# A change to a kernel

A Trainium2 kernel in Tile for eight cores. Each change is traced through the code before it is run; then its result is given, and at the end why.

## The inputs

From the reference program:

~~~python
D_MODEL = 1024
BATCH = 1
SEQ = 256
DEPTH = 2
D_MIX = D_MODEL
D_MLSTM = D_MIX // 2
D_SB = D_MIX - D_MLSTM
H_MLSTM = 4
DH_MLSTM = D_MLSTM // H_MLSTM
H_SB = 8
DH_SB = D_SB // H_SB
CONV_K = 4
MLSTM_CHUNK = 64
SB_BLOCK = 128
P_IN = 4 * D_MLSTM + 2 * H_MLSTM + 3 * D_SB
D_FF_DENSE = 2752
N_EXPERTS = 8
TOP_K = 2
D_FF_EXPERT = 3584
N_DENSE_LAYERS = (DEPTH + 1) // 2
N_MOE_LAYERS = DEPTH // 2
EPS = 1e-6
M_INIT = -1e30
kernel_name = 'hybrid_mlstm_stickbreak_moe'
_drawn_inputs = setup_float32
def setup_float32(seed: int = 0) -> dict:
    key = jax.random.key(0)
    ks = jax.random.split(key, 20)
    f32 = jnp.float32
    nrm = lambda k, shape, fan_in: jax.random.normal(k, shape, f32) * (fan_in ** -0.5)
    return {
        'x': jax.random.normal(ks[0], (BATCH, SEQ, D_MODEL), f32),
        'norm_mix_g': 1.0 + 0.02 * jax.random.normal(ks[1], (DEPTH, D_MODEL), f32),
        'w_in': nrm(ks[2], (DEPTH, D_MODEL, P_IN), D_MODEL),
        'b_igate': 0.1 * jax.random.normal(ks[3], (DEPTH, H_MLSTM), f32),
        'b_fgate': 3.0 + 3.0 * jax.random.uniform(ks[4], (DEPTH, H_MLSTM), f32),
        'conv_w': nrm(ks[5], (DEPTH, CONV_K, 2 * D_MLSTM), CONV_K),
        'conv_b': 0.02 * jax.random.normal(ks[6], (DEPTH, 2 * D_MLSTM), f32),
        'g_mlstm': 1.0 + 0.02 * jax.random.normal(ks[7], (DEPTH, D_MLSTM), f32),
        'g_sb': 1.0 + 0.02 * jax.random.normal(ks[8], (DEPTH, D_SB), f32),
        'w_out': nrm(ks[9], (DEPTH, D_MIX, D_MODEL), D_MIX),
        'norm_ffn_g': 1.0 + 0.02 * jax.random.normal(ks[10], (DEPTH, D_MODEL), f32),
        'ffn_w_gate': nrm(ks[11], (N_DENSE_LAYERS, D_MODEL, D_FF_DENSE), D_MODEL),
        'ffn_w_up': nrm(ks[12], (N_DENSE_LAYERS, D_MODEL, D_FF_DENSE), D_MODEL),
        'ffn_w_down': nrm(ks[13], (N_DENSE_LAYERS, D_FF_DENSE, D_MODEL), D_FF_DENSE),
        'w_router': nrm(ks[14], (N_MOE_LAYERS, D_MODEL, N_EXPERTS), D_MODEL),
        'moe_w_gate': nrm(ks[15], (N_MOE_LAYERS, N_EXPERTS, D_MODEL, D_FF_EXPERT), D_MODEL),
        'moe_w_up': nrm(ks[16], (N_MOE_LAYERS, N_EXPERTS, D_MODEL, D_FF_EXPERT), D_MODEL),
        'moe_w_down': nrm(ks[17], (N_MOE_LAYERS, N_EXPERTS, D_FF_EXPERT, D_MODEL), D_FF_EXPERT),
        'norm_final_g': 1.0 + 0.02 * jax.random.normal(ks[18], (D_MODEL,), f32),
    }
def setup_float32(seed=0):
    import zlib
    import numpy as np
    out = dict(_drawn_inputs(seed))
    spreads = {}
    factors = {'b_igate': 38.205,
     'conv_b': 3.439,
     'g_mlstm': 2.902,
     'norm_final_g': 8.381,
     'g_sb': 3.972,
     'norm_ffn_g': 3.289}
    for name, (base, spread) in spreads.items():
        noise = np.random.default_rng([zlib.crc32(name.encode()), seed]).standard_normal(out[name].shape)
        drawn = base * np.exp(spread * noise) if base else spread * noise
        out[name] = __import__('jax').numpy.asarray(drawn.astype(out[name].dtype))
    for name, factor in factors.items():
        out[name] = (out[name] * factor).astype(out[name].dtype)
    return out
def setup_inputs():
    return {k: jnp.asarray(v).astype(jnp.bfloat16) for k, v in setup_float32(0).items()}
~~~

## The kernel

This version passes the check below.

~~~python
import math
from concourse import bass, mybir
from concourse.masks import make_identity
from concourse.kernels.custom_comms.mesh import tile_mesh_allgather_device, tile_mesh_alltoall_device
G = [list(range(8))]
C3 = ("core_a", "core_b", "hbm")
AF = mybir.ActivationFunctionType
ALU = mybir.AluOpType
BF = mybir.dt.bfloat16
F32 = mybir.dt.float32
EPS = 1e-6
SILU = "silu_and_others"
LNEXP = "natural_log_exp_and_others"
NEG = -1e30
NW = 704
FFT = [(0, 128), (128, 128), (256, 88)]
SLOTS = 128
MINW = 104
def input_shard_spec():
    return {
        "w_out": (None, None, C3),
        "ffn_w_gate": (None, None, C3),
        "ffn_w_up": (None, None, C3),
        "ffn_w_down": (None, C3, None),
        "moe_w_gate": (None, C3, None, None),
        "moe_w_up": (None, C3, None, None),
        "moe_w_down": (None, C3, None, None),
    }
def kernel(tc, ins, outs):
    nc = tc.nc
    V, S, PE, GP = nc.vector, nc.scalar, nc.tensor, nc.gpsimd
    out = outs[0]
    pools = [
        tc.sbuf_pool(name="persist", bufs=1),
        tc.sbuf_pool(name="work", bufs=1),
        tc.psum_pool(name="psum", bufs=1),
    ]
    P, W, PSP = [p.__enter__() for p in pools]
    def ps(shape=(128, 512), dt=F32, tag="ps", bufs=4):
        return PSP.tile(list(shape), dt, name="ps", tag=tag, bufs=bufs)
    cnt = [0]
    def wt(shape, dt, name, bufs=1):
        return W.tile(list(shape), dt, name=name, tag=name, bufs=bufs)
    def allgather(o, i, pat="R p f -> S p R f"):
        tile_mesh_allgather_device(tc, o, i, pat, replica_groups=G)
    manual = tc.manual_schedule(engines={mybir.EngineType.PE, mybir.EngineType.Activation, mybir.EngineType.DVE})
    manual.__enter__()
    def gather2(*items):
        with tc.collective(replica_groups=G, shared_outs=[o for o, _, _ in items], sems=len(items)) as cc:
            for sem, (o, i, pat) in zip(cc.sems, items):
                cc.remote_dma_broadcast_einops(o, i, remote_sem=sem, repeat=pat)
            for sem, (o, i, pat) in zip(cc.sems, items):
                cc.wait_inc(sem, 16, acquire=[o])
    def gate(d, g, why="pace"):
        tc.add_manual_dep(
            d.ins, g.ins.name, mybir.DependencyInfo(mybir.DependencyClass.Sync, mybir.DependencyReason.DATA), reason=why
        )
    epsc = P.tile([128, 1], F32, name="epsc")
    V.memset(epsc[:], EPS)
    lneps = P.tile([128, 1], F32, name="lneps")
    V.memset(lneps[:], math.log(EPS))
    def rsq(o, i, eps=True):
        if eps:
            S.activation(o, i, AF.Ln, bias=epsc[0 : o.shape[0], :])
        else:
            S.activation(o, i, AF.Ln)
        return S.activation(o, o, AF.Exp, scale=-0.5)
    def tt(o, a, b, op):
        V.tensor_tensor(o, a, b, op)
    spid = nc.sync.partition_id()
    vpid = nc.vector.partition_id()
    wide = P.tile([128, 256], BF, name="wide")
    V.memset(wide[:], 0.0)
    iden = P.tile([128, 128], BF, name="iden")
    make_identity(nc, iden[:])
    blk = [None] * 7
    NB = 4
    NEXT = [0]
    def load_next(n, after=None):
        for _ in range(n):
            b, w, a = NEXT[0] // 6, NEXT[0] // 2 % 3, NEXT[0] % 2
            NEXT[0] += 1
            c = slice(512 * b, 512 * b + 512)
            if a == 0:
                if w == 0:
                    blk[b] = []
                shape = [128, 8, 512] if w < 2 else [128, 4, 1024]
                blk[b].append(P.tile(shape, BF, name="mw", tag=("mg", "mu", "md")[w], bufs=NB))
            t = blk[b][w]
            if w < 2:
                src = ins[("moe_w_gate", "moe_w_up")[w]][0, 0, :, c].rearrange("(k p) n -> p k n", p=128)
            else:
                src = ins["moe_w_down"][0, 0, c, :].rearrange("(k p) n -> p k n", p=128)
            h = t.shape[1] // 2
            d = nc.sync.dma_start(out=t[:, a * h : a * h + h], in_=src[:, a * h : a * h + h])
            if after is not None:
                gate(d, after)
    L0cm = tc.sbuf_pool(name="l0", bufs=1, side="right")
    L0 = L0cm.__enter__()
    def load_win(wi, l, eng, pid, after=None, part=None):
        w = ins["w_in"]
        def col(off, n):
            return w[l, :, bass.ds(off, n)].rearrange("(k p) n -> p k n", p=128)
        m = pid // 2
        def one(dst, off, n):
            d = eng.dma_start(out=wi[:, :, dst : dst + n], in_=col(off, n))
            if after is not None:
                gate(d, after)
        if part == 0:
            one(448, pid * 64 + 2056, 64)
            one(512, pid * 64 + 2568, 64)
            one(640, pid * 64 + 1536, 64)
            one(0, m * 128, 128)
            one(128, m * 128 + 512, 128)
            return
        if part is None:
            load_win(wi, l, eng, pid, after, 0)
        one(384, pid * 64 + 3080, 64)
        one(320, pid * 64 + 1024, 64)
        one(256, m * 256 - pid * 64 + 1088, 64)
    nc.scalar.preload_act_table_set(LNEXP)
    ifg = P.tile([128, 2, 8, 8], BF, name="ifg")
    rows0 = L0.tile([8, 128], BF, name="rows0")
    nc.sync.dma_start(out=rows0[:], in_=ins["norm_mix_g"][0, :].rearrange("(k p) -> k p", p=128))
    xt = L0.tile([128, 2, 1024], BF, name="xt", tag="xt")
    for t in range(2):
        nc.sync.dma_start(out=xt[:, t, :], in_=ins["x"][0, t * 128 : (t + 1) * 128, :])
    for l in range(1):
        nc.sync.dma_start(out=ifg[:, l], in_=ins["w_in"][l, :, 2048:2056].rearrange("(k p) n -> p k n", p=128))
    stat = L0.tile([128, 3, 1024], BF, name="stat", tag="fd")
    cwf, gf = stat[0:8, 0, :], stat[32:34]
    cbf = stat[64:65, 0:2, :].rearrange("o l (j c) -> o l j c", j=2)
    bif = L0.tile([33, 2, 4], BF, name="bif")
    nc.sync.dma_start(out=cwf, in_=ins["conv_w"].rearrange("l t c -> (l t) c"))
    nc.sync.dma_start(out=gf[:, 0, 0:512], in_=ins["g_sb"][:, :])
    nc.sync.dma_start(out=gf[:, 0, 512:1024], in_=ins["g_mlstm"][:, :])
    nc.sync.dma_start(out=gf[:, 1, :], in_=ins["norm_ffn_g"][:, :])
    nc.sync.dma_start(out=gf[:, 2, :], in_=ins["norm_mix_g"][:, :])
    nc.sync.dma_start(out=cbf, in_=ins["conv_b"].rearrange("(o l) (j c) -> o l j c", o=1, j=2))
    nc.sync.dma_start(out=bif[0:1], in_=ins["b_igate"].rearrange("(o l) h -> o l h", o=1))
    nc.sync.dma_start(out=bif[32:33], in_=ins["b_fgate"].rearrange("(o l) h -> o l h", o=1))
    rows = L0.tile([8, 5, 128], BF, name="rows")
    small = P.tile([128, 22], F32, name="small")
    smallb = P.tile([128, 2], F32, name="smallb")
    rowb = P.tile([128, 2, 2, 128], BF, name="rowb")
    GP.memset(rowb[:], 0.0)
    c_cw = [[0, 8], [4, 12]]
    c_g, c_gffn, c_gmix = 16, 18, 20
    wi0 = L0.tile([128, 8, NW], BF, name="wi0")
    wi1 = P.tile([128, 8, NW], BF, name="wi1")
    V.memset(wi0[:, :, 576:640], 0.0)
    GP.memset(wi1[:, :, 576:640], 0.0)
    load_win(wi0, 0, nc.sync, spid, part=0)
    load_win(wi0, 0, nc.sync, spid, part=1)
    for l in range(1, 2):
        nc.sync.dma_start(out=ifg[:, l], in_=ins["w_in"][l, :, 2048:2056].rearrange("(k p) n -> p k n", p=128))
    wrb = P.tile([128, 8], BF, name="wrb")
    nc.sync.dma_start(out=wrb[:], in_=ins["w_router"][0, bass.ds(spid * 128, 128), :])
    def load_gfb(after):
        gfb = M.tile([128, 256], BF, name="gfb")
        for q in range(4):
            d = nc.sync.dma_start(
                out=gfb[32 * q : 32 * q + 32, :],
                in_=ins["norm_final_g"][256 * q : 256 * q + 256].rearrange("(o f) -> o f", o=1).to_broadcast([32, 256]),
            )
            gate(d, after)
        return gfb
    def load_wout(l, pool, after=None):
        t = pool.tile([128, 8, 128], BF, name=f"wo{l}")
        for h in range(2):
            d = nc.sync.dma_start(
                out=t[64 - 64 * h : 128 - 64 * h],
                in_=ins["w_out"][l, 512 * h : 512 * h + 512, :].rearrange("(r p) n -> p r n", p=64),
            )
            if after is not None:
                gate(d, after)
        return t
    wo = [load_wout(0, L0), None]
    fg = L0.tile([128, 8, 344], BF, name="fg")
    fu = L0.tile([128, 8, 344], BF, name="fu")
    fd = L0.tile([128, 3, 1024], BF, name="fd", tag="fd")
    nc.sync.dma_start(out=fg[:], in_=ins["ffn_w_gate"][0].rearrange("(k p) n -> p k n", p=128))
    nc.sync.dma_start(out=fu[:], in_=ins["ffn_w_up"][0].rearrange("(k p) n -> p k n", p=128))
    for i, (o, n) in enumerate(FFT):
        nc.sync.dma_start(out=fd[0:n, i, :], in_=ins["ffn_w_down"][0, o : o + n, :])
    load_next(3)
    def tri(name, dt, fill_in, fill_out, pat, cm, op):
        t = P.tile([128, 128], dt, name=name)
        GP.memset(t[:], fill_in)
        GP.affine_select(out=t[:], in_=t[:], compare_op=op, fill=fill_out, base=0, pattern=[[pat, 128]], channel_multiplier=cm)
        return t
    mask_strict = tri("mask_strict", BF, 0.0, NEG, 1, -1, ALU.is_gt)
    mask_incl = tri("mask_incl", BF, 0.0, NEG, 1, -1, ALU.is_ge)
    tri_neg = tri("tri_neg", F32, -1.0, 0.0, -1, 1, ALU.is_ge)
    neg1 = P.tile([128, 128], F32, name="neg1")
    V.memset(neg1[:], -1.0)
    onef = P.tile([128, 128], F32, name="onef")
    V.memset(onef[:], 1.0)
    inv1k = P.tile([128, 128], F32, name="inv1k")
    V.memset(inv1k[:], 1.0 / 1024)
    oneb = P.tile([128, 256], BF, name="oneb")
    V.memset(oneb[:], 1.0)
    mean_s = P.tile([64, 128], BF, name="mean_s")
    V.memset(mean_s[:, 0:64], 1.0 / 64)
    V.memset(mean_s[:, 64:128], 0.0)
    mean_m = P.tile([128, 128], BF, name="mean_m")
    V.memset(mean_m[:, 0:64], 0.0)
    V.memset(mean_m[:, 64:128], 1.0 / 128)
    half1 = P.tile([128, 128], BF, name="half1")
    V.memset(half1[:], 0.0)
    V.memset(half1[0:1, 64:128], 1.0)
    d2b = P.tile([128, 256], BF, name="d2b")
    LA = P.tile([128, 256], F32, name="LA")
    RB = P.tile([128, 256], F32, name="RB")
    part = P.tile([128, 256], F32, name="part")
    for t in (d2b, LA, RB, part):
        GP.memset(t[:], 0.0)
    GP.memset(LA[32:33, :], -1.0)
    GP.memset(RB[0:1, :], 1.0)
    epsh = P.tile([128, 1], F32, name="epsh")
    V.memset(epsh[0:64], EPS)
    V.memset(epsh[64:128], 0.0)
    lno = P.tile([128, 256], F32, name="lno")
    V.memset(lno[0:64], 0.0)
    tri_pos = iota_i = selb = sel17 = fsum = None
    def late_constants():
        nonlocal tri_pos, iota_i, selb, sel17, fsum
        tri_pos = tri("tri_pos", BF, 1.0, 0.0, 1, -1, ALU.is_gt)
        iota_i = P.tile([128, 128], F32, name="iota_i")
        GP.iota(iota_i[:], pattern=[[1, 128]], base=0, channel_multiplier=0, allow_small_or_imprecise_dtypes=True)
        selm = P.tile([128, 32], F32, name="selm")
        V.tensor_reduce(selm[:, 0:16], iden[:].rearrange("p (r j) -> p j r", j=16), mybir.AxisListType.X, ALU.add)
        V.memset(selm[:, 16:32], 0.0)
        selb = P.tile([128, 2, 32], BF, name="selb")
        V.memset(selb[:], 0.0)
        for t in range(2):
            V.tensor_copy(selb[:, t, 16 * t : 16 * t + 16], selm[:, 0:16])
        sel17 = P.tile([128, 17], F32, name="sel17")
        V.tensor_copy(sel17[:, 0:16], selm[:, 0:16])
        V.tensor_copy(sel17[:, 16:17], selm[:, bass.ds(vpid, 1)])
        fsum = P.tile([128, 128], F32, name="fsum")
        for a in range(4):
            for b in range(4):
                V.tensor_scalar(
                    fsum[32 * a : 32 * a + 32, 32 * b : 32 * b + 32], iden[32 * a : 32 * a + 32, 32 * a : 32 * a + 32],
                    1.0 / 1024, None, ALU.mult,
                )
    def gate_cols(l, wi):
        for j, c in enumerate((576, 608)):
            V.tensor_copy(wi[:, :, c : c + 1], ifg[:, l, :, bass.ds(vpid // 2 + 4 * j, 1)])
    def sc(c, p0=0, p1=128):
        return small[p0:p1, c : c + 1]
    def warm(src, n=1):
        pw = ps(tag="warm", bufs=1)
        for _ in range(n):
            PE.matmul(pw[:, 0:256], lhsT=iden[:], rhs=src[:, 0:256], start=True, stop=True)
    warm(wide, 9)
    def own_slices():
        vm2 = vpid // 2
        V.tensor_copy(rows[:, 0:2, :], cwf.rearrange("p (j c) -> p j c", j=2)[:, :, bass.ds(vm2 * 128, 128)])
        V.tensor_copy(
            rows[0:2, 2, :].rearrange("p (j c) -> p j c", j=2),
            gf[:, 0, :].rearrange("p (j c) -> p j c", j=2)[:, :, bass.ds(vpid * 64, 64)],
        )
        V.tensor_copy(rows[0:2, 3:5, :], gf[:, 1:3, bass.ds(vpid * 128, 128)])
        V.tensor_copy(rowb[0:1], cbf[:, :, :, bass.ds(vm2 * 128, 128)])
        for p in (0, 32):
            V.tensor_copy(smallb[p : p + 1, :], bif[p : p + 1, :, bass.ds(vm2, 1)])
    g0 = P.tile([128, 8], F32, name="g0")
    ss = wt([128, 2], F32, "ss")
    rstd_t = wt([128, 2], F32, "rstd_t", 2)
    rstd_b = wt([128, 256], F32, "rstd_b", 2)
    sqx = L0.tile([128, 1024], BF, name="sqx", tag="act")
    xg = L0.tile([128, 8, 256], BF, name="xg", tag="xg")
    xo = L0.tile([128, 2, 128], BF, name="xo")
    hT = wt([128, 256], F32, "hT", 2)
    for t in range(2):
        S.activation(sqx[:], xt[:, t, :], AF.Square, accum_out=ss[:, t : t + 1])
    S.activation(rstd_t[:], ss[:], AF.Ln, scale=1.0 / 1024, bias=epsc[:])
    S.activation(rstd_t[:], rstd_t[:], AF.Exp, scale=-0.5)
    pt = ps((128, 256), BF)
    PE.transpose(pt[:, 0:8], rows0[:], iden[0:8, 0:8])
    V.tensor_copy(g0[:], pt[:, 0:8])
    own_slices()
    for k in range(8):
        pt = ps((128, 256), BF)
        for t in range(2):
            PE.transpose(pt[:, 128 * t : 128 * t + 128], xt[:, t, 128 * k : 128 * k + 128], iden[:])
        if k in (5, 7):
            S.activation(xg[:, k, :], pt[:], AF.Copy, scale=g0[:, k : k + 1])
        else:
            V.tensor_scalar(xg[:, k, :], pt[:], g0[:, k : k + 1], None, ALU.mult)
    gate_cols(0, wi0)
    def stats0():
        pb = ps()
        for t in range(2):
            dg = wt([128, 128], F32, "dg", 2)
            V.tensor_scalar(dg[:], iden[:], rstd_t[:, t : t + 1], None, ALU.mult)
            PE.matmul(pb[:, 128 * t : 128 * t + 128], lhsT=onef[:, 0:128], rhs=dg[:], start=True, stop=True)
        V.tensor_copy(rstd_b[:], pb[:, 0:256])
        return rstd_b, rstd_t
    def own_residual():
        V.tensor_copy(xo[:], xt[:, :, bass.ds(vpid * 128, 128)])
        pt = ps((128, 256), BF)
        for t in range(2):
            PE.transpose(pt[:, 128 * t : 128 * t + 128], xo[:, t, :], iden[:])
        V.tensor_copy(hT[:], pt[:])
    def small_columns():
        pt = ps((128, 256), BF)
        for j in range(5):
            n = 8 if j < 2 else 2
            c = 8 * j if j < 2 else 12 + 2 * j
            PE.transpose(pt[:, c : c + n], rows[0:n, j, :], iden[0:n, 0:n])
        V.tensor_copy(small[:], pt[:, 0:22])
    cdiag = [[[None] * 4 for _ in range(2)] for _ in range(2)]
    cds = [L0.tile([128, 8, 128], BF, name="cd0"), P.tile([128, 8, 128], BF, name="cd1")]
    def conv_diag(l, eng):
        for j in range(2):
            for t in range(4):
                eng.tensor_scalar(cds[l][:, j * 4 + t, :], iden[:], sc(c_cw[l][j] + t), None, ALU.mult)
                cdiag[l][j][t] = cds[l][:, j * 4 + t, :]
    rw = P.tile([128, 16], F32, name="rw")
    rwq = P.tile([128, 16], BF, name="rwq")
    def order(inst, after):
        tc.add_manual_dep(
            inst.ins, after.ins.name, mybir.DependencyInfo(mybir.DependencyClass.NoSync, mybir.DependencyReason.SCHED_ONLY),
            reason="table",
        )
        return inst
    def norm_send(h, gcol):
        hg = wt([128, 256], BF, "hg")
        V.tensor_scalar(hg[:], h[:], gcol, None, ALU.mult)
        sq = wt([128, 256], BF, "sqh")
        S.activation(sq[:], h[:], AF.Square)
        pq = ps()
        PE.matmul(pq[0:1, 0:256], lhsT=oneb[:, 0:1], rhs=sq[:], start=True, stop=True)
        sqr = wt([1, 256], F32, "sqr")
        sent = V.tensor_copy(sqr[:], pq[0:1, 0:256])
        hga = wt([128, 8, 256], BF, "gath", 2)
        gather2((hga[:], hg[:], "R p f -> S p R f"), (part[0:8, :], sqr[:], "R p f -> S (R p) f"))
        warm(hg, 15)
        def stats(need_rt=True):
            pb = ps(tag="acc", bufs=2)
            PE.matmul(pb[:, 0:256], lhsT=inv1k[:], rhs=part[:], start=True, stop=True)
            rb = wt([128, 256], F32, "rstd_b", 2)
            last = rsq(rb[:], pb[:, 0:256])
            if not need_rt:
                return rb, last
            p2 = ps(tag="acc", bufs=2)
            for t in range(2):
                PE.matmul(p2[:, t : t + 1], lhsT=part[:, 128 * t : 128 * t + 128], rhs=inv1k[:, 0:1], start=True, stop=True)
            rt = wt([128, 2], F32, "rstd_t", 2)
            rsq(rt[:], p2[:, 0:2])
            return rb, rt
        return hga, stats, sent
    def mixer(l, wi, xr, stats):
        def proj(o, c0, n):
            for k in range(8):
                m = PE.matmul(o, lhsT=wi[:, k, c0 : c0 + n], rhs=xr[:, k, :], start=(k == 0), stop=(k == 7))
            return m
        def acc(o, w, x, start=False, stop=False):
            PE.matmul(o, lhsT=w, rhs=x, start=start, stop=stop, skip_group_check=True)
        H0, H1, F = slice(0, 64), slice(64, 128), slice(32, 33)
        qn = wt([128, 2, 260], BF, "qn")
        GP.memset(qn[:, :, 0:3], 0.0)
        if l:
            gate_cols(1, wi1)
        psb = ps()
        mm = proj(psb[:, 0:256], 448, 128)
        rb, rt = stats()
        po = ps()
        proj(po[:, 0:256], 576, 128)
        sbq = wt([64, 256], BF, "sbq")
        sbk = wt([64, 256], BF, "sbk")
        V.scalar_tensor_tensor(sbq[:], psb[H0, 0:256], 0.125, rb[H0], ALU.mult, ALU.mult)
        tt(sbk[:], psb[H1, 0:256], rb[H1], ALU.mult)
        pqk = ps()
        proj(pqk[:, 0:256], 0, 128)
        oif = wt([128, 256], F32, "oif")
        tt(oif[:], po[:, 0:256], rb[:], ALU.mult)
        if l == 0:
            small_columns()
        fa = wt([33, 256], F32, "fa")
        bfc, bic = smallb[32:33, l : l + 1], smallb[0:1, l : l + 1]
        S.activation(fa[F], oif[F], AF.Abs, bias=bfc)
        S.activation(fa[F], fa[F], AF.Exp, scale=-1.0)
        S.activation(fa[F], fa[F], AF.Ln, bias=1.0)
        mn = wt([33, 256], F32, "mn")
        V.tensor_scalar(mn[F], oif[F], bfc, 0.0, ALU.add, ALU.min)
        z = ps(tag="z", bufs=1)
        acc(z[:, 0:128], iden[:], mask_strict[:], start=True)
        acc(z[:, 256:384], iden[:], mask_strict[:])
        acc(z[:, 0:256], sbk[:, 0:128], sbq[:])
        acc(z[:, 256:384], sbk[:, 128:256], sbq[:, 128:256])
        proj(pqk[:, 256:512], 128, 128)
        if l == 0:
            conv_diag(0, V)
            own_residual()
        tt(qn[:, 0, 3:259], pqk[:, 0:256], rb[:], ALU.mult)
        za = wt([128, 384], F32, "za")
        S.activation(za[:], z[:, 0:384], AF.Abs)
        S.activation(za[:], za[:], AF.Exp, scale=-1.0)
        S.activation(za[:], za[:], AF.Ln, bias=1.0)
        tt(mn[F], mn[F], fa[F], ALU.subtract)
        tt(qn[:, 1, 3:259], pqk[:, 256:512], rb[:], ALU.mult)
        pc = ps()
        for j in range(2):
            for t in range(4):
                PE.matmul(pc[:, 256 * j : 256 * j + 256], lhsT=cdiag[l][j][t], rhs=qn[:, j, t : t + 256], start=(t == 0), stop=False)
            PE.matmul(pc[:, 256 * j : 256 * j + 256], lhsT=rowb[:, l, j, :], rhs=oneb[:], start=False, stop=True)
        Fr = wt([1, 256], F32, "Fr")
        V.tensor_tensor_scan(Fr[:], mn[F], wide[F], 0.0, ALU.add, ALU.add)
        S.activation(lno[H1], oif[H1], AF.Exp, scale=-1.0)
        S.activation(lno[H1], lno[H1], AF.Ln, bias=1.0)
        sp = wt([128, 384], F32, "sp")
        V.scalar_tensor_tensor(sp[:], z[:, 0:384], 0.0, za[:], ALU.max, ALU.add)
        pv = ps()
        def values(t):
            for k in range(8):
                PE.matmul(
                    pv[:, 256 * t : 256 * t + 192], lhsT=xr[:, k, 128 * t : 128 * t + 128], rhs=wi[:, k, 256:448],
                    start=(k == 0), stop=(k == 7),
                )
        values(0)
        acc(z[:, 0:256], tri_neg[:], sp[:, 0:256])
        acc(z[:, 256:384], tri_neg[:], sp[:, 256:384])
        acc(z[:, 128:256], neg1[:], sp[:, 256:384], stop=True)
        ec = wt([128, 512], F32, "ec")
        S.activation(ec[:], pc[:], AF.Exp, scale=-1.0)
        S.activation(ec[:], ec[:], AF.Ln, bias=1.0)
        S.activation(ec[:], ec[:], AF.Exp, scale=-1.0)
        V.scalar_tensor_tensor(LA[0:1], oif[0:1], bic, Fr[:], ALU.add, ALU.subtract)
        V.tensor_tensor_scan(RB[32:33], LA[0:1], LA[0:1], -3.0e38, ALU.max, ALU.max)
        pd = ps()
        acc(pd[:, 0:128], iden[:], mask_incl[:], start=True)
        acc(pd[:, 256:384], iden[:], mask_incl[:])
        acc(pd[:, 0:256], LA[:, 0:128], RB[:])
        acc(pd[:, 256:384], LA[:, 128:256], RB[:, 128:256], stop=True)
        values(1)
        vm = wt([128, 2, 192], BF, "vm")
        aT = wt([128, 384], BF, "aT")
        S.activation(aT[:], z[:, 0:384], AF.Exp)
        wd = wt([128, 384], F32, "wd")
        S.activation(wd[:], pd[:, 0:384], AF.Exp)
        for t in range(2):
            S.activation(vm[:, t, :], pv[:, 256 * t : 256 * t + 192], AF.Copy, scale=rt[:, t : t + 1])
        qk = wt([128, 512], BF, "qk")
        tt(qk[:], pc[:], ec[:], ALU.mult)
        nm = wt([1, 256], F32, "nm")
        tt(nm[:], Fr[:], RB[32:33], ALU.add)
        em = wt([1, 256], F32, "em")
        S.activation(em[:], nm[:], AF.Exp, scale=-2.0, bias=lneps[0:1])
        pS = ps()
        PE.matmul(pS[:, 0:256], lhsT=qk[:, 256:384], rhs=qk[:, 0:256], start=True, stop=True)
        PE.matmul(pS[:, 256:384], lhsT=qk[:, 384:512], rhs=qk[:, 128:256], start=True, stop=True)
        sw = wt([128, 384], BF, "sw")
        V.scalar_tensor_tensor(sw[:], pS[:, 0:384], 128.0 ** -0.5, wd[:], ALU.mult, ALU.mult)
        pn = ps()
        pden = ps()
        PE.matmul(pden[0:1, 0:256], lhsT=oneb[:, 0:1], rhs=sw[:, 0:256], start=True, stop=False)
        PE.matmul(pden[0:1, 128:256], lhsT=oneb[:, 0:1], rhs=sw[:, 256:384], start=False, stop=True)
        pnf = ps()
        PE.matmul(pnf[:, 0:256], lhsT=vm[:, 0, 0:128], rhs=sw[:, 0:256], start=True, stop=False)
        PE.matmul(pnf[:, 128:256], lhsT=vm[:, 1, 0:128], rhs=sw[:, 256:384], start=False, stop=True)
        PE.matmul(pn[H0, 0:256], lhsT=vm[:, 0, 128:192], rhs=aT[:, 0:256], start=True, stop=False, skip_group_check=True)
        PE.matmul(pn[H0, 128:256], lhsT=vm[:, 1, 128:192], rhs=aT[:, 256:384], start=False, stop=True, skip_group_check=True)
        d2 = wt([1, 256], F32, "d2")
        S.activation(d2[:], pden[0:1, 0:256], AF.Square, scale=EPS ** 0.5)
        sqn = wt([128, 256], BF, "sqn")
        S.activation(sqn[:], pnf[:, 0:256], AF.Square)
        sqs = wt([64, 256], BF, "sqs")
        S.activation(sqs[:], pn[H0, 0:256], AF.Square)
        PE.matmul(pn[H1, 0:256], lhsT=vm[:, 0, 64:128], rhs=sw[:, 0:256], start=True, stop=False, skip_group_check=True)
        PE.matmul(pn[H1, 128:256], lhsT=vm[:, 1, 64:128], rhs=sw[:, 256:384], start=False, stop=True, skip_group_check=True)
        tt(d2b[0:1], d2[:], em[:], ALU.max)
        pm = ps()
        PE.matmul(pm[:, 0:256], lhsT=mean_s[0:64, :], rhs=sqs[:], start=True, stop=False)
        PE.matmul(pm[:, 0:256], lhsT=mean_m[:], rhs=sqn[:], start=False, stop=False)
        PE.matmul(pm[:, 0:256], lhsT=half1[:], rhs=d2b[:], start=False, stop=True)
        warm(sqn, 15)
        dd = wt([128, 256], F32, "dd")
        S.activation(dd[:], pm[:, 0:256], AF.Ln, bias=epsh[:])
        V.scalar_tensor_tensor(dd[:], dd[:], -0.5, lno[:], ALU.mult, ALU.subtract)
        S.activation(dd[:], dd[:], AF.Exp)
        mixed = wt([128, 256], BF, "mixed")
        sent = V.scalar_tensor_tensor(mixed[:], pn[:, 0:256], sc(c_g + l), dd[:], ALU.mult, ALU.mult)
        load_next(1 + l, sent)
        warm(mixed, 15)
        return mixed
    def out_proj(l, mixed, h):
        mx = wt([128, 8, 256], BF, "gath", 2)
        allgather(mx[:], mixed[:])
        po = ps()
        for r in range(8):
            PE.matmul(po[:, 0:256], lhsT=wo[l][:, r, :], rhs=mx[:, r, :], start=(r == 0), stop=(r == 7))
        warm(mx[:, 0], 7)
        hn = wt([128, 256], F32, "hT", 2)
        tt(hn[:], po[:, 0:256], h[:], ALU.add)
        return hn
    mixed = mixer(0, wi0, xg, stats0)
    late_constants()
    h = out_proj(0, mixed, hT)
    conv_diag(1, GP)
    GP.memset(rw[:], 0.0)
    GP.tensor_scalar(rw[:, 0:8], wrb[:], sc(c_gffn + 1), None, ALU.mult)
    GP.memset(rwq[:], 0.0)
    GP.memset(rwq[:, 8:9], 1.0)
    hga, stats, sent = norm_send(h, sc(c_gffn))
    load_win(wi1, 1, nc.sync, spid, sent)
    load_next(2, sent)
    act = L0.tile([128, 3, 256], BF, name="act", tag="act")
    for i, (o, n) in enumerate(FFT):
        pg = ps()
        for c0, w in ((0, fg), (256, fu)):
            for k in range(8):
                mm = PE.matmul(pg[0:n, c0 : c0 + 256], lhsT=w[:, k, o : o + n], rhs=hga[:, k, :], start=(k == 0), stop=(k == 7))
        if i == 0:
            rb, last = stats(False)
            last = order(S.preload_act_table_set(SILU), last)
        t1 = wt([128, 256], F32, "ft1", 2)
        tt(t1[0:n], pg[0:n, 0:256], rb[0:n], ALU.mult)
        last = order(S.activation(t1[0:n], t1[0:n], AF.Silu), last)
        u1 = wt([128, 256], F32, "fu1", 2)
        tt(u1[0:n], pg[0:n, 256:512], rb[0:n], ALU.mult)
        tt(act[0:n, i, :], t1[0:n], u1[0:n], ALU.mult)
    order(S.preload_act_table_set(LNEXP), last)
    snd = L0.tile([128, 8, 256], BF, name="snd", tag="xt")
    rcv = L0.tile([128, 8, 256], BF, name="rcv", tag="xg")
    pds = [ps() for _ in range(4)]
    for i, (o, n) in enumerate(FFT):
        if i == 2:
            warm(fd[:, 0], 1)
        for r in range(8):
            PE.matmul(
                pds[r // 2][:, 256 * (r % 2) : 256 * (r % 2) + 256], lhsT=fd[0:n, i, 128 * r : 128 * r + 128], rhs=act[0:n, i, :],
                start=(i == 0 and r % 2 == 0), stop=(i == 2), skip_group_check=True,
            )
    for r2 in range(4):
        o = snd[:, 2 * r2 : 2 * r2 + 2, :]
        sent = (S.copy if r2 % 2 else V.tensor_copy)(o, pds[r2][:].rearrange("p (a b) -> p a b", a=2))
    load_next(1, sent)
    warm(fd[:, 0], 20)
    tile_mesh_alltoall_device(tc, rcv[:], snd[:], replica_groups=G)
    pr = ps()
    for r in range(8):
        PE.matmul(pr[:, 0:256], lhsT=iden[:], rhs=rcv[:, r, :], start=(r == 0), stop=(r == 7))
    hn = wt([128, 256], F32, "hT", 2)
    warm(rcv[:, 0], 7)
    tt(hn[:], pr[:, 0:256], h[:], ALU.add)
    h = hn
    hga, stats, sent = norm_send(h, sc(c_gmix + 1))
    wo[1] = load_wout(1, P, sent)
    load_next(9, sent)
    L0cm.__exit__(None, None, None)
    Mcm = tc.sbuf_pool(name="moe", bufs=1, side="right")
    M = Mcm.__enter__()
    mixed = mixer(1, wi1, hga, stats)
    h = out_proj(1, mixed, h)
    def mt(shape, dt, name, bufs=1, tag=None):
        return M.tile(list(shape), dt, name=name, tag=tag or name, bufs=bufs)
    sq = mt([128, 256], BF, "sqh")
    S.activation(sq[:], h[:], AF.Square)
    hb = mt([128, 2, 256], BF, "hb")
    V.tensor_scalar(hb[:, 0, :], h[:], sc(c_gffn + 1), None, ALU.mult)
    V.tensor_copy(
        hb[:, 1, :].rearrange("p (t s i) -> p t s i", t=2, i=16), h[:].rearrange("p (s t i) -> p t s i", t=2, i=16)
    )
    pl = ps()
    PE.matmul(pl[0:16, 0:256], lhsT=rw[:], rhs=h[:], start=True, stop=False)
    PE.matmul(pl[0:16, 0:256], lhsT=rwq[:], rhs=sq[:], start=False, stop=True)
    plr = mt([16, 256], F32, "plr")
    V.tensor_copy(plr[:], pl[0:16, 0:256])
    pt = ps((128, 512), BF)
    for j in range(2):
        for t in range(2):
            PE.transpose(pt[:, 256 * j + 128 * t : 256 * j + 128 * t + 128], hb[:, j, 128 * t : 128 * t + 128], iden[:])
    ht = mt([128, 256], BF, "ht")
    last = S.copy(ht[:], pt[:, 0:256])
    lpart = mt([128, 256], F32, "lpart")
    hta = mt([128, 8, 256], BF, "hta", tag="hr")
    gather2((lpart[:], plr[:], "R p f -> S (R p) f"), (hta[:], ht[:], "R p f -> S p R f"))
    warm(hb[:, 0], 10)
    hz = mt([128, 2, 128], BF, "hz")
    V.tensor_copy(hz[:], pt[:, 256:512].rearrange("p (t f) -> p t f", t=2))
    plg = ps()
    for t in range(2):
        lastmm = PE.matmul(plg[:, 32 * t : 32 * t + 17], lhsT=lpart[:, 128 * t : 128 * t + 128], rhs=sel17[:], start=True, stop=True)
    load_next(2, last)
    gfb = load_gfb(last)
    load_next(24 - NEXT[0], last)
    lg = mt([128, 2, 32], F32, "lg")
    V.tensor_copy(lg[:, :, 0:17], plg[:, 0:64].rearrange("p (a b) -> p a b", a=2)[:, :, 0:17])
    r2t = mt([128, 2], F32, "r2t")
    S.activation(r2t[:], plg[:, 0:64].rearrange("p (a b) -> p a b", a=2)[:, :, 8], AF.Ln, scale=1.0 / 1024, bias=epsc[:])
    S.activation(r2t[:], r2t[:], AF.Exp, scale=-0.5)
    warm(hb[:, 0], 6)
    m8 = mt([128, 2, 8], F32, "m8")
    for t in range(2):
        V.max(m8[:, t, :], lg[:, t, 0:8])
    msk = mt([128, 2], F32, "msk")
    tt(msk[:], lg[:, :, 16], m8[:, :, 1], ALU.is_ge)
    mskb = mt([128, 2], BF, "mskb")
    V.tensor_copy(mskb[:], msk[:])
    pp = ps()
    PE.matmul(pp[:, 0:2], lhsT=tri_pos[:], rhs=mskb[:], start=True, stop=False, skip_group_check=True)
    PE.matmul(pp[:, 1:2], lhsT=oneb[:, 0:128], rhs=mskb[:, 0:1], start=False, stop=False, skip_group_check=True)
    for t in range(2):
        PE.matmul(pp[:, 2:3], lhsT=oneb[:, 0:128], rhs=mskb[:, t : t + 1], start=False, stop=(t == 1), skip_group_check=True)
    warm(hb[:, 0], 6)
    yt = mt([128, 2, 8, 128], BF, "yt")
    hv = hta[:].rearrange("p r (t f) -> p r t f", t=2)
    def scale_tokens(t, hf):
        o, i = yt[:, t, 4 * hf : 4 * hf + 4], hv[:, 4 * hf : 4 * hf + 4, t, :]
        if t:
            return V.tensor_scalar(o, i, r2t[:, t : t + 1], None, ALU.mult)
        return S.activation(o, i, AF.Copy, scale=r2t[:, t : t + 1])
    scale_tokens(0, 0)
    scale_tokens(1, 0)
    last = scale_tokens(0, 1)
    pos = mt([128, 3], F32, "pos")
    V.tensor_copy(pos[:], pp[:, 0:3])
    comb = mt([128, 2], F32, "comb")
    def combine():
        dl = mt([128, 2, 2], F32, "dl")
        tt(dl[:, 0, :], m8[:, :, 1], m8[:, :, 0], ALU.subtract)
        tt(dl[:, 1, :], lg[:, :, 16], m8[:, :, 0], ALU.subtract)
        for i in range(2):
            tt(dl[:, i, :], dl[:, i, :], r2t[:], ALU.mult)
        last = S.activation(dl[:], dl[:], AF.Exp)
        V.tensor_scalar(dl[:, 0, :], dl[:, 0, :], 1.0, None, ALU.add)
        V.reciprocal(dl[:, 0, :], dl[:, 0, :])
        tt(comb[:], dl[:, 1, :], dl[:, 0, :], ALU.mult)
        tt(comb[:], comb[:], msk[:], ALU.mult)
        return last
    def dispatch(ps_, ysel, first):
        Pm = mt([128, 2, 128], BF, "Pm")
        for t in range(2):
            V.tensor_scalar(Pm[:, t, :], iota_i[:], ps_[:, t : t + 1], msk[:, t : t + 1], ALU.is_equal, ALU.mult)
        if first:
            scale_tokens(1, 1)
            ci = mt([1, 2], mybir.dt.int32, "ci")
            V.tensor_copy(ci[:, 0:1], pos[0:1, 2:3])
            V.tensor_scalar(ci[:, 1:2], pos[0:1, 2:3], 1.0 * MINW, 1.0 * SLOTS, ALU.max, ALU.min)
        for q in range(2):
            pg = ps()
            for k in range(4):
                for t in range(2):
                    PE.matmul(pg[:, 128 * k : 128 * k + 128], lhsT=yt[:, t, 4 * q + k, :], rhs=Pm[:, t, :], start=(t == 0), stop=(t == 1))
            o = ysel[:, 4 * q : 4 * q + 4, :]
            i = pg[:].rearrange("p (k s) -> p k s", k=4)
            V.tensor_copy(o[:, 0:2], i[:, 0:2])
            S.copy(o[:, 2:4], i[:, 2:4])
        if first:
            width = nc.values_load(
                ci[0:1, 1:2], engines=(mybir.EngineType.PE,), min_val=MINW, max_val=SLOTS,
                skip_runtime_bounds_check_because="clamped on chip",
            )
            PE.move_shape([SHAPE], [[(1, width)]])
            return nc.values_load(
                ci[0:1, 0:1], min_val=0, max_val=256, skip_runtime_bounds_check_because="a count of 256 tokens"
            )
    def scatter_weights(ps_):
        Pc = mt([128, 2, 128], BF, "Pc")
        for t in range(2):
            V.tensor_scalar(Pc[:, t, :], iota_i[:], ps_[:, t : t + 1], comb[:, t : t + 1], ALU.is_equal, ALU.mult)
        return Pc
    def scatter_matrix(Pc, pct):
        pt = ps((128, 256), BF)
        for t in range(2):
            PE.transpose(pt[:, 128 * t : 128 * t + 128], Pc[:, t, :], iden[:])
        V.tensor_copy(pct[:].rearrange("p (t s i) -> p t s i", t=2, i=16), pt[:].rearrange("p (s t i) -> p t s i", t=2, i=16))
    SHAPE = PE.shape_register(0)
    pgs = []
    def hidden(g, u, f0, ysel, last=None, step=None):
        if step is None:
            pg = ps()
        elif step < 2:
            pg = ps(tag="warm" if step else "z", bufs=1)
            pgs.append(pg)
        else:
            pg = pgs[step % 2]
        for i in range(2):
            c = slice(128 * (f0 + i), 128 * (f0 + i) + 128)
            for c0, w in ((0, g), (256, u)):
                for k in range(8):
                    o, x = pg[:, c0 + 128 * i : c0 + 128 * i + 128], ysel[:, k, :]
                    if step is not None and step >= 2:
                        o, x = o.shape_from_register(SHAPE), x.shape_from_register(SHAPE)
                    PE.matmul(o, lhsT=w[:, k, c], rhs=x, start=(k == 0), stop=(k == 7))
        sg = mt([128, 256], F32, "sg", 2)
        act = S.activation(sg[:], pg[:, 0:256], AF.Silu)
        if last is not None:
            order(act, last)
        ma = mt([128, 256], BF, "ma", 2)
        tt(ma[:], sg[:], pg[:, 256:512], ALU.mult)
        return ma, act
    def experts(ysel, last):
        pdn = [ps(tag="acc", bufs=2) for _ in range(2)]
        def down(f2, ma, hfs=(0, 1)):
            for hf in hfs:
                for i in range(2):
                    f4 = 2 * (f2 % 2) + i
                    PE.matmul(
                        pdn[hf][:], lhsT=ma[:, 128 * i : 128 * i + 128], rhs=blk[f2 // 2][2][:, f4, 512 * hf : 512 * hf + 512],
                        start=(f2 == 0 and i == 0), stop=(f2 == 13 and i == 1),
                    )
        prev = None
        for f2 in range(14):
            b = f2 // 2
            if f2 % 2 == 0 and b >= 4:
                load_next(6)
            ma, last = hidden(blk[b][0], blk[b][1], 2 * (f2 % 2), ysel, last, f2)
            if f2:
                down(f2 - 1, prev)
            if f2 == 1:
                pc = scatter_weights(pos)
            if f2 == 2:
                scatter_matrix(pc, pct)
            prev = ma
        yo = mt([128, 1024], BF, "yo")
        for hf in range(2):
            down(13, prev, (hf,))
            c = 512 * hf
            V.tensor_copy(yo[:, c : c + 256], pdn[hf][:, 0:256])
            last = order(S.copy(yo[:, c + 256 : c + 512], pdn[hf][:, 256:512]), last)
        return yo, last
    ysel = mt([128, 8, 128], BF, "ysel")
    pct = mt([128, 256], BF, "pct")
    count = dispatch(pos, ysel, True)
    last = combine()
    last = order(S.preload_act_table_set(SILU), last)
    yo, last = experts(ysel, last)
    s2 = mt([128, 2, 1024], BF, "s2")
    r2 = mt([128, 2, 1024], BF, "r2", tag="hr")
    for hf in range(2):
        for t in range(2):
            po = ps()
            PE.matmul(po[:], lhsT=pct[:, 128 * t : 128 * t + 128], rhs=yo[:, 512 * hf : 512 * hf + 512], start=True, stop=True)
            (S.copy if t else V.tensor_copy)(s2[:, t, 512 * hf : 512 * hf + 512], po[:])
    own = s2[:, :, bass.ds(vpid * 128, 128)]
    tt(own, own, hz[:], ALU.add)
    with tc.If(count > SLOTS):
        pos2 = mt([128, 2], F32, "pos2")
        V.tensor_scalar(pos2[:], pos[:, 0:2], -1.0 * SLOTS, None, ALU.add)
        ysel2 = mt([128, 8, 128], BF, "ysel")
        pct2 = mt([128, 256], BF, "pct")
        dispatch(pos2, ysel2, False)
        scatter_matrix(scatter_weights(pos2), pct2)
        acc = mt([128, 1024], F32, "acc")
        V.memset(acc[:], 0.0)
        with tc.For_i(0, 14, 1) as it:
            g = P.tile([128, 8, 256], BF, name="g2", tag="mg", bufs=NB)
            u = P.tile([128, 8, 256], BF, name="u2", tag="mu", bufs=NB)
            d = P.tile([128, 2, 1024], BF, name="d2", tag="md", bufs=NB)
            for o, n in ((g, "moe_w_gate"), (u, "moe_w_up")):
                nc.sync.dma_start(out=o[:], in_=ins[n][0, 0, :, bass.ds(it * 256, 256)].rearrange("(k p) n -> p k n", p=128))
            nc.sync.dma_start(out=d[:], in_=ins["moe_w_down"][0, 0, bass.ds(it * 256, 256), :].rearrange("(k p) n -> p k n", p=128))
            ma = hidden(g, u, 0, ysel2)[0]
            for hf in range(2):
                po = ps()
                for i in range(2):
                    PE.matmul(po[:], lhsT=ma[:, 128 * i : 128 * i + 128], rhs=d[:, i, 512 * hf : 512 * hf + 512], start=(i == 0), stop=(i == 1))
                o = acc[:, 512 * hf : 512 * hf + 512]
                tt(o, po[:], o, ALU.add)
        yo2 = mt([128, 1024], BF, "yo")
        V.tensor_copy(yo2[:], acc[:])
        for t in range(2):
            for hf in range(2):
                po = ps()
                PE.matmul(po[:], lhsT=pct2[:, 128 * t : 128 * t + 128], rhs=yo2[:, 512 * hf : 512 * hf + 512], start=True, stop=True)
                o = s2[:, t, 512 * hf : 512 * hf + 512]
                tt(o, po[:], o, ALU.add)
    tick = mt([1, 1], BF, "tick")
    last = S.copy(tick[:], s2[0:1, 0, 0:1])
    order(S.preload_act_table_set(LNEXP), last)
    tile_mesh_alltoall_device(tc, r2[:], s2[:], "R (S p) t f -> S (R p) t f", replica_groups=G)
    pf = ps()
    for q in range(4):
        for t in range(2):
            PE.matmul(
                pf[32 * q : 32 * q + 32, 0:256], lhsT=selb[:, t, :], rhs=r2[:, t, 256 * q : 256 * q + 256],
                start=(t == 0), stop=(t == 1), tile_position=(0, 32 * q),
            )
    fsq = mt([128, 256], BF, "fsq")
    fss = mt([128, 1], F32, "fss")
    S.activation(fsq[:], pf[:, 0:256], AF.Square, accum_out=fss[:])
    pfs = ps()
    PE.matmul(pfs[:, 0:1], lhsT=fsum[:], rhs=fss[:], start=True, stop=True)
    frs = mt([128, 1], F32, "frs")
    rsq(frs[:], pfs[:, 0:1])
    yf = mt([128, 256], BF, "yf")
    V.scalar_tensor_tensor(yf[:], pf[:, 0:256], frs[:], gfb[:], ALU.mult, ALU.mult)
    fin = mt([128, 8, 256], BF, "fin")
    allgather(fin[:], yf[:])
    for q in range(4):
        dst = out[0, :, 256 * q : 256 * q + 256].rearrange("(r p) f -> p r f", p=32)
        (nc.sync if q % 2 else nc.scalar).dma_start(out=dst, in_=fin[32 * q : 32 * q + 32, :, :])
    manual.__exit__(None, None, None)
    Mcm.__exit__(None, None, None)
    for p in reversed(pools):
        p.__exit__(None, None, None)
~~~

## The check

Each version is built for the chip and then run in the instruction-level simulator with its race detector on. The run must end, and the outputs must be finite and agree with the reference within bounds. A version can fail by a data race, a semaphore race, a deadlock, NaN or inf, wrong values, a read of memory that it has not written, or a refusal by the build. The simulator fills memory that was never written with NaN and refuses most reads of bytes that still belong to an earlier tile. Tile gives a tile its slot at its first write; tiles of one tag take their slots in the order in which the code first writes them, while other ready work may be reordered; a deadlock over slots is found when the kernel is built.

## Change 1, to the kernel above

~~~diff
--- before.py
+++ after.py
@@ -131,14 +131,6 @@
     cwf, gf = stat[0:8, 0, :], stat[32:34]
     cbf = stat[64:65, 0:2, :].rearrange("o l (j c) -> o l j c", j=2)
     bif = L0.tile([33, 2, 4], BF, name="bif")
-    nc.sync.dma_start(out=cwf, in_=ins["conv_w"].rearrange("l t c -> (l t) c"))
-    nc.sync.dma_start(out=gf[:, 0, 0:512], in_=ins["g_sb"][:, :])
-    nc.sync.dma_start(out=gf[:, 0, 512:1024], in_=ins["g_mlstm"][:, :])
-    nc.sync.dma_start(out=gf[:, 1, :], in_=ins["norm_ffn_g"][:, :])
-    nc.sync.dma_start(out=gf[:, 2, :], in_=ins["norm_mix_g"][:, :])
-    nc.sync.dma_start(out=cbf, in_=ins["conv_b"].rearrange("(o l) (j c) -> o l j c", o=1, j=2))
-    nc.sync.dma_start(out=bif[0:1], in_=ins["b_igate"].rearrange("(o l) h -> o l h", o=1))
-    nc.sync.dma_start(out=bif[32:33], in_=ins["b_fgate"].rearrange("(o l) h -> o l h", o=1))
     rows = L0.tile([8, 5, 128], BF, name="rows")
     small = P.tile([128, 22], F32, name="small")
     smallb = P.tile([128, 2], F32, name="smallb")
@@ -149,7 +141,6 @@
     wi0 = L0.tile([128, 8, NW], BF, name="wi0")
     wi1 = P.tile([128, 8, NW], BF, name="wi1")
     V.memset(wi0[:, :, 576:640], 0.0)
-    GP.memset(wi1[:, :, 576:640], 0.0)
     load_win(wi0, 0, nc.sync, spid, part=0)
     load_win(wi0, 0, nc.sync, spid, part=1)
     for l in range(1, 2):
@@ -175,15 +166,6 @@
             if after is not None:
                 gate(d, after)
         return t
-    wo = [load_wout(0, L0), None]
-    fg = L0.tile([128, 8, 344], BF, name="fg")
-    fu = L0.tile([128, 8, 344], BF, name="fu")
-    fd = L0.tile([128, 3, 1024], BF, name="fd", tag="fd")
-    nc.sync.dma_start(out=fg[:], in_=ins["ffn_w_gate"][0].rearrange("(k p) n -> p k n", p=128))
-    nc.sync.dma_start(out=fu[:], in_=ins["ffn_w_up"][0].rearrange("(k p) n -> p k n", p=128))
-    for i, (o, n) in enumerate(FFT):
-        nc.sync.dma_start(out=fd[0:n, i, :], in_=ins["ffn_w_down"][0, o : o + n, :])
-    load_next(3)
     def tri(name, dt, fill_in, fill_out, pat, cm, op):
         t = P.tile([128, 128], dt, name=name)
         GP.memset(t[:], fill_in)
@@ -214,9 +196,9 @@
     RB = P.tile([128, 256], F32, name="RB")
     part = P.tile([128, 256], F32, name="part")
     for t in (d2b, LA, RB, part):
-        GP.memset(t[:], 0.0)
-    GP.memset(LA[32:33, :], -1.0)
-    GP.memset(RB[0:1, :], 1.0)
+        V.memset(t[:], 0.0)
+    V.memset(LA[32:33, :], -1.0)
+    V.memset(RB[0:1, :], 1.0)
     epsh = P.tile([128, 1], F32, name="epsh")
     V.memset(epsh[0:64], EPS)
     V.memset(epsh[64:128], 0.0)
@@ -266,6 +248,24 @@
         V.tensor_copy(rowb[0:1], cbf[:, :, :, bass.ds(vm2 * 128, 128)])
         for p in (0, 32):
             V.tensor_copy(smallb[p : p + 1, :], bif[p : p + 1, :, bass.ds(vm2, 1)])
+    GP.dma_start(out=bif[0:1], in_=ins["b_igate"].rearrange("(o l) h -> o l h", o=1))
+    GP.dma_start(out=bif[32:33], in_=ins["b_fgate"].rearrange("(o l) h -> o l h", o=1))
+    GP.dma_start(out=cwf, in_=ins["conv_w"].rearrange("l t c -> (l t) c"))
+    GP.dma_start(out=cbf, in_=ins["conv_b"].rearrange("(o l) (j c) -> o l j c", o=1, j=2))
+    GP.dma_start(out=gf[:, 0, 0:512], in_=ins["g_sb"][:, :])
+    GP.dma_start(out=gf[:, 0, 512:1024], in_=ins["g_mlstm"][:, :])
+    GP.dma_start(out=gf[:, 1, :], in_=ins["norm_ffn_g"][:, :])
+    GP.dma_start(out=gf[:, 2, :], in_=ins["norm_mix_g"][:, :])
+    wo = [load_wout(0, L0), None]
+    fg = L0.tile([128, 8, 344], BF, name="fg")
+    fu = L0.tile([128, 8, 344], BF, name="fu")
+    fd = L0.tile([128, 3, 1024], BF, name="fd", tag="fd")
+    nc.sync.dma_start(out=fg[:], in_=ins["ffn_w_gate"][0].rearrange("(k p) n -> p k n", p=128))
+    nc.sync.dma_start(out=fu[:], in_=ins["ffn_w_up"][0].rearrange("(k p) n -> p k n", p=128))
+    for i, (o, n) in enumerate(FFT):
+        nc.sync.dma_start(out=fd[0:n, i, :], in_=ins["ffn_w_down"][0, o : o + n, :])
+    load_next(3)
+    GP.memset(wi1[:, :, 576:640], 0.0)
     g0 = P.tile([128, 8], F32, name="g0")
     ss = wt([128, 2], F32, "ss")
     rstd_t = wt([128, 2], F32, "rstd_t", 2)
@@ -281,7 +281,6 @@
     pt = ps((128, 256), BF)
     PE.transpose(pt[:, 0:8], rows0[:], iden[0:8, 0:8])
     V.tensor_copy(g0[:], pt[:, 0:8])
-    own_slices()
     for k in range(8):
         pt = ps((128, 256), BF)
         for t in range(2):
@@ -379,6 +378,7 @@
         oif = wt([128, 256], F32, "oif")
         tt(oif[:], po[:, 0:256], rb[:], ALU.mult)
         if l == 0:
+            own_slices()
             small_columns()
         fa = wt([33, 256], F32, "fa")
         bfc, bic = smallb[32:33, l : l + 1], smallb[0:1, l : l + 1]
~~~

### Trace

1. Hunks in order.
 - Hunk 1 drops eight `nc.sync.dma_start` loads into `cwf`, `gf`, `cbf` (views of `stat`, tag "fd") and `bif`.
 - Hunk 2 drops the `GP.memset` of `wi1[:, :, 576:640]`.
 - Hunk 3 drops `wo`, `fg`, `fu`, `fd`, their loads and `load_next(3)`.
 - Hunk 4 moves the memsets of `d2b`, `LA`, `RB`, `part` from GP to V.
 - Hunk 5 puts the eight small loads back on the GP queue, then the hunk 3 lines, then the `wi1` memset.
 - Hunk 6 removes `own_slices()` before the transpose loop.
 - Hunk 7 calls it in `mixer` at l = 0, ahead of `small_columns()`.

2. Are all eight loads back, with the same bytes? `bif[0:1]`, `bif[32:33]`, `cwf`, `cbf`, `gf[:, 0, 0:512]`, `gf[:, 0, 512:1024]`, `gf[:, 1, :]`, `gf[:, 2, :]` all reappear with unchanged sources. `own_slices` reads `cwf` (rows 0 to 7, plane 0), `gf[:, 0, :]`, `gf[:, 1:3, ...]` (rows 32 and 33), `cbf` (row 64, planes 0 and 1) and `bif` rows 0 and 32. Every byte read has a writer under the same name.

3. Is a GP queue DMA legal here? The operands are DRAM and SBUF; the tiles are BF and the inputs are bfloat16, so there is no cast. The Trainium skill's DMA page restricts only the plain transpose to the hardware generators; a plain copy may be issued from GpSimd. Destination partitions are dim 0 in each case: `cwf` is [8,1024], `gf` parts are [2,512] or [2,1024], `cbf` is [1,2,2,512]. The last dim is contiguous on both sides, so descriptors are few. VectorE may hold up descriptor writing in a 2-port mode, but every such VectorE instruction ends, so this costs time only.

4. Tag "fd" has one slot. `stat` is first written by the `cwf` DMA on GP. `fd` is first written by `nc.sync.dma_start(out=fd[0:n, i, :], ...)`, still after `cwf` in the code. So the order of first writes is stat, then fd. The release of `stat` waits for all its accessors, the last now being `own_slices` inside `mixer(0, ...)`. Could `own_slices` wait, through any chain, on `fd`?

5. Follow DVE in its manual order up to `own_slices`: constant memsets, `g0` copy, xg scalings, `gate_cols(0, wi0)`, in `mixer` the `stats0` scalings and copy to `rstd_b`, then `sbq`, `sbk`, `oif`, then `own_slices`. Inputs are `rows0`, `xt`, `ifg[:, 0]`, `wi0`. Their sync loads are all written before the `wo`, `fg`, `fu`, `fd` loads. Even with the sync queue stopped at the first `fd` load, everything ahead of it has been issued. What stands behind it is `load_next(3)`, first needed by `experts`, and later loads, many of them gated on `sent`. None feeds `own_slices`. Nor does the first reader of `fd`, in the dense part after `out_proj(0, ...)`, come before it. The chain is open, so no cycle.

6. The other wait of `own_slices` is on GP. The eight DMAs follow the identity, `rowb` memset and masks on GP, and `GP.memset(qn[:, :, 0:3], 0.0)` follows them in the code. None of those needs a DVE result from after `own_slices`. The `wi1` memset has a persistent tile with no earlier tenant. GP therefore always advances.

7. PSUM slots, tag "ps", four buffers. Sequence in mixer 0: `psb`, `pb` of `stats0`, `po`, `pqk`, then `pt` of `small_columns`. The fifth takes a slot released by DVE reads (the copy to `rstd_b`, or those for `sbq`, `sbk` and `oif`), all of which precede `own_slices` on DVE. PE's transposes of `rows` wait on DVE's `own_slices`; DVE's copy to `small` waits on those transposes. `own_slices` itself takes no PSUM tile and waits on no later PE work. That order holds.

8. Does every consumer of the outputs of `own_slices` come after the new call? `rows` is read by `small_columns()` on the next line. `smallb` is first read by `S.activation(fa[F], oif[F], AF.Abs, bias=bfc)`, after it. `rowb` is read in the `pc` matmuls, later. `small` is read by `conv_diag(0, V)`, `sc(c_g + l)`, `sc(c_gffn)` and the rest, all later. Layer 1 reuses the persistent `small`, `smallb`, `rowb`; `own_slices` fills both layers (`rowb[0:1]` spans both l). The `rowb` memset on GP still precedes its copy in the code, so the write order is tracked.

9. Reads of `stat` by DVE against the `fd` loads: could `fd` land first? The slot is granted only after the release of `stat`, which depends on all accessors, including the three `gf`/`cwf` copies and the `rowb` copy. In the old code too the `fd` loads stood ahead of `own_slices()` in the text; what settles it, though, is the release rule, and step 5 shows it can be met.

10. `wi1`: the memset covers columns 576 to 639. `load_win(wi1, ...)` writes 448, 512, 640 with 64 each, 0 and 128 with 128 each, and 384, 320, 256 with 64 each: 0 to 575 and 640 to 703. They are disjoint. `gate_cols(1, wi1)` then overwrites columns 576 and 608, after the memset in the code. `proj(po, 576, 128)` finds all bytes written.

11. V memsets: `d2b` is BF, the rest F32; the starts at partitions 0 and 32 are plain SBUF outputs with no inputs, so the two-input hang condition does not arise. The row overrides `LA[32:33]` and `RB[0:1]` follow the whole memsets on the same engine; Tile tracks the overlap. `part[0:8]` is later written by peers in `gather2`; `part` is named in `shared_outs`. How the collective holds peers off until a local writer is done is not printed; the dependency is on the same tile, now with a DVE writer, and that memset is near the start of a strict queue, many steps before `norm_send`.

12. Names: `load_wout`, `load_next` and `FFT` are defined before the moved block; `wo` is bound before `out_proj` runs. No tile shape, tag or count changed, so space totals stay.

13. Weighing. No fault was found. The riskiest new access is the late read of `stat` while `fd` waits for its slot; it closes because the DVE inputs before `own_slices` are all loaded ahead of `fd` and the first reader of `fd` comes after mixer 0. Remaining doubt lies in the builder's handling of a longer slot wait. The forecast is that it passes.

Verdict before the run: it passes the check (chance of passing: 90 in 100).

### Result

The version passed the check.

## Why change 1 passed

A near version deadlocked:

~~~text
concourse.bass_interp.DeadlockException: Deadlock detected!
Tile qn_832 (needed by I-833, InstMemset from kernel.py::364) is waiting for a slot of tag 'qn' (without tag= or offset=, a tile's tag is its name) of pool 'work' (bufs=1); all of that tag's slots are held by qn_285.
Tile stat_131 (needed by I-226, InstDMACopy from kernel.py::263) is waiting for a slot of tag 'fd' of pool 'l0' (bufs=1); all of that tag's slots are held by fd_158.
If the tiles on a line above must be live at the same time, raise bufs= for their tag or give some of them another tag.
[cut]
~~~

From that version to this one:

~~~diff
--- before.py
+++ after.py
@@ -142,5 +142,4 @@
     wi1 = P.tile([128, 8, NW], BF, name="wi1")
     V.memset(wi0[:, :, 576:640], 0.0)
-    GP.memset(wi1[:, :, 576:640], 0.0)
     load_win(wi0, 0, nc.sync, spid, part=0)
     load_win(wi0, 0, nc.sync, spid, part=1)
@@ -168,13 +167,4 @@
                 gate(d, after)
         return t
-    wo = [load_wout(0, L0), None]
-    fg = L0.tile([128, 8, 344], BF, name="fg")
-    fu = L0.tile([128, 8, 344], BF, name="fu")
-    fd = L0.tile([128, 3, 1024], BF, name="fd", tag="fd")
-    nc.sync.dma_start(out=fg[:], in_=ins["ffn_w_gate"][0].rearrange("(k p) n -> p k n", p=128))
-    nc.sync.dma_start(out=fu[:], in_=ins["ffn_w_up"][0].rearrange("(k p) n -> p k n", p=128))
-    for i, (o, n) in enumerate(FFT):
-        nc.sync.dma_start(out=fd[0:n, i, :], in_=ins["ffn_w_down"][0, o : o + n, :])
-    load_next(3)
     def tri(name, dt, fill_in, fill_out, pat, cm, op):
         t = P.tile([128, 128], dt, name=name)
@@ -207,7 +197,7 @@
     part = P.tile([128, 256], F32, name="part")
     for t in (d2b, LA, RB, part):
-        GP.memset(t[:], 0.0)
-    GP.memset(LA[32:33, :], -1.0)
-    GP.memset(RB[0:1, :], 1.0)
+        V.memset(t[:], 0.0)
+    V.memset(LA[32:33, :], -1.0)
+    V.memset(RB[0:1, :], 1.0)
     epsh = P.tile([128, 1], F32, name="epsh")
     V.memset(epsh[0:64], EPS)
@@ -267,4 +257,14 @@
     GP.dma_start(out=gf[:, 1, :], in_=ins["norm_ffn_g"][:, :])
     GP.dma_start(out=gf[:, 2, :], in_=ins["norm_mix_g"][:, :])
+    wo = [load_wout(0, L0), None]
+    fg = L0.tile([128, 8, 344], BF, name="fg")
+    fu = L0.tile([128, 8, 344], BF, name="fu")
+    fd = L0.tile([128, 3, 1024], BF, name="fd", tag="fd")
+    nc.sync.dma_start(out=fg[:], in_=ins["ffn_w_gate"][0].rearrange("(k p) n -> p k n", p=128))
+    nc.sync.dma_start(out=fu[:], in_=ins["ffn_w_up"][0].rearrange("(k p) n -> p k n", p=128))
+    for i, (o, n) in enumerate(FFT):
+        nc.sync.dma_start(out=fd[0:n, i, :], in_=ins["ffn_w_down"][0, o : o + n, :])
+    load_next(3)
+    GP.memset(wi1[:, :, 576:640], 0.0)
     g0 = P.tile([128, 8], F32, name="g0")
     ss = wt([128, 2], F32, "ss")
~~~

The tightest place is tag "fd" of pool `l0`, which has one slot and two tenants. `stat` holds the small parameter loads that `own_slices()` reads, all but those in `bif`. `fd` is read only in the dense part, after `out_proj(0, mixed, hT)`. The settled rule is that Tile grants a slot at the first write, in the order in which the code writes the tiles.

In the near version the block with `fd = L0.tile([128, 3, 1024], BF, name="fd", tag="fd")` and its loads stood before the GP loads. `fd_158` therefore took the slot, and `stat_131` waited for it at I-226, an InstDMACopy, likely the `cwf` load. The copies from `stat` in `own_slices()` then have no data. DVE stops there in mixer 0, ahead of `small_columns()`, so the readers that would release `fd_158` are never reached. `qn_832` waiting on `qn_285` is likely a consequence: layer 1's `GP.memset(qn[:, :, 0:3], 0.0)` needs layer 0's `qn` released.

This version moves that block below `GP.dma_start(out=gf[:, 2, :], in_=ins["norm_mix_g"][:, :])`. `stat` goes first, and `fd` waits for `own_slices()`. Nothing that call needs waits on `fd`: `rows0`, `xt`, `ifg[:, 0]` and `wi0` are loaded earlier on the sync queue. In the kernel before the change, the sync loads of `stat` stood ahead of `fd` and gave the same order.

On a chip. No chip run of this version is shown, and a pass in the simulator leaves that open.

The trace in hindsight. The forecast was right. Step 4 set down the order of first writes, stat then fd, and asked whether `own_slices` could wait on `fd`; step 5 closed it by following DVE's inputs up to that call. The near version's message confirms the rule used: with the order reversed, `stat_131` waits on `fd_158`. The pass settles, for the simulator, the doubt in step 13 about "a longer slot wait", and step 11's open point on `part` and peers, which rested on collective code that is not printed.

To carry over. When loads move to another queue or place in the code, list the first writes of every tile that shares a single-slot tag, and check that the first tenant's last reader does not depend on the second tenant.
